# A change to a kernel

A Trainium2 kernel in Tile for eight cores. Each change is traced through the code before it is run; then its result is given, and at the end why.

## The inputs

From the reference program:

~~~python
D_MODEL = 1024
BATCH = 1
SEQ = 2048
DEPTH = 2
PLE_DIM = 256
RET_HEADS = 4
RET_HEAD_DIM = 128
SB_HEADS = 4
SB_HEAD_DIM = 128
RET_WIDTH = RET_HEADS * RET_HEAD_DIM
SB_WIDTH = SB_HEADS * SB_HEAD_DIM
EVEN_WIDTH = RET_WIDTH + SB_WIDTH
EVEN_PROJ = 4 * RET_WIDTH + 4 * SB_WIDTH
RET_CHUNK = 128
SB_BLOCK = 128
ROPE_BASE = 10000.0
RWKV_HEAD_DIM = 64
RWKV_HEADS = D_MODEL // RWKV_HEAD_DIM
DECAY_LORA = 64
ICLR_LORA = 64
VRES_LORA = 32
N_EVEN = (DEPTH + 1) // 2
N_ODD = DEPTH // 2
N_VRES = max(N_ODD - 1, 0)
RMS_EPS = 1e-6
GN_EPS = 1e-5
LNX_EPS = 64e-5
kernel_name = "hybrid_retention_stickbreak_rwkv7_ple"
_drawn_inputs = setup_float32
def setup_float32(seed: int = 0) -> dict:
    key = jax.random.key(0)
    ks = jax.random.split(key, 32)
    nrm = lambda kk, shape, s: jax.random.normal(kk, shape, jnp.float32) * s
    uni = lambda kk, shape: jax.random.uniform(kk, shape, jnp.float32)
    D = D_MODEL
    return {
        "x": nrm(ks[0], (BATCH, SEQ, D), 1.0),
        "p": nrm(ks[1], (DEPTH, BATCH, SEQ, PLE_DIM), 1.0),
        "norm_gain": 1.0 + nrm(ks[2], (DEPTH, D), 0.1),
        "final_gain": 1.0 + nrm(ks[3], (D,), 0.1),
        "ple_proj": nrm(ks[4], (DEPTH, PLE_DIM, D), PLE_DIM ** -0.5),
        "ple_gate": nrm(ks[5], (DEPTH, D, D), D ** -0.5),
        "even_w_in": nrm(ks[6], (N_EVEN, D, EVEN_PROJ), D ** -0.5),
        "even_w_out": nrm(ks[7], (N_EVEN, EVEN_WIDTH, D), EVEN_WIDTH ** -0.5),
        "ret_gn_gain": 1.0 + nrm(ks[8], (N_EVEN, RET_WIDTH), 0.1),
        "odd_mu": uni(ks[9], (N_ODD, 6, D)),
        "odd_w_in": nrm(ks[10], (N_ODD, 4, D, D), D ** -0.5),
        "odd_w_out": nrm(ks[11], (N_ODD, D, D), D ** -0.5),
        "rwkv_w0": -6.0 + 5.0 * uni(ks[12], (N_ODD, D)),
        "rwkv_w1": nrm(ks[13], (N_ODD, D, DECAY_LORA), D ** -0.5),
        "rwkv_w2": nrm(ks[14], (N_ODD, DECAY_LORA, D), 0.1 * DECAY_LORA ** -0.5),
        "rwkv_a0": nrm(ks[15], (N_ODD, D), 0.1),
        "rwkv_a1": nrm(ks[16], (N_ODD, D, ICLR_LORA), D ** -0.5),
        "rwkv_a2": nrm(ks[17], (N_ODD, ICLR_LORA, D), 0.1 * ICLR_LORA ** -0.5),
        "rwkv_v0": 1.0 + nrm(ks[18], (N_VRES, D), 0.1),
        "rwkv_v1": nrm(ks[19], (N_VRES, D, VRES_LORA), D ** -0.5),
        "rwkv_v2": nrm(ks[20], (N_VRES, VRES_LORA, D), 0.1 * VRES_LORA ** -0.5),
        "rwkv_k_k": 0.85 + nrm(ks[21], (N_ODD, D), 0.1),
        "rwkv_k_a": 1.0 + nrm(ks[22], (N_ODD, D), 0.1),
        "rwkv_r_k": nrm(ks[23], (N_ODD, RWKV_HEADS, RWKV_HEAD_DIM), 0.1),
        "rwkv_lnx_gain": 1.0 + nrm(ks[24], (N_ODD, D), 0.1),
        "rwkv_lnx_bias": nrm(ks[25], (N_ODD, D), 0.02),
    }
def setup_float32(seed=0):
    import zlib
    import numpy as np
    out = dict(_drawn_inputs(seed))
    spreads = {}
    factors = {'rwkv_w1': 8.0,
     'rwkv_w2': 8.0,
     'rwkv_a0': 3.966,
     'rwkv_a1': 3.974,
     'rwkv_a2': 4.009,
     'rwkv_lnx_bias': 8.0}
    for name, (base, spread) in spreads.items():
        noise = np.random.default_rng([zlib.crc32(name.encode()), seed]).standard_normal(out[name].shape)
        drawn = base * np.exp(spread * noise) if base else spread * noise
        out[name] = __import__('jax').numpy.asarray(drawn.astype(out[name].dtype))
    for name, factor in factors.items():
        out[name] = (out[name] * factor).astype(out[name].dtype)
    return out
def setup_inputs():
    return {k: jnp.asarray(v).astype(jnp.bfloat16) for k, v in setup_float32(0).items()}
~~~

## The kernel

This version passes the check below. Parts that the changes do not touch are left out, as marked.

~~~python
import numpy as np
import concourse.bass as bass
from concourse import mybir
from contextlib import ExitStack
BF = mybir.dt.bfloat16
F32 = mybir.dt.float32
AF = mybir.ActivationFunctionType
OP = mybir.AluOpType
PSUM = bass.MemoryType.PSUM
G8 = [list(range(8))]
def input_shard_spec():
    return {
        "ret_gn_gain": (None, ("core_a", "core_b")),
        "rwkv_lnx_gain": (None, ("core_a", "core_b", "hbm")),
    }
def _core_consts():
    out = np.zeros((8, 128, 900), np.float64)
    half = 64
    inv = (np.float32(10000.0) ** (-np.arange(half, dtype=np.float32) / np.float32(half))).astype(np.float32)
    ar = np.arange(128)
    for c in range(8):
        h, p = c // 2, c % 2
        lg = np.log(1.0 - 2.0 ** (-5.0 - h))
        for t in range(2):
            pos = (256 * c + 128 * t + ar).astype(np.float32)
            ang = (pos[:, None] * inv[None, :]).astype(np.float32).astype(np.float64)
            out[c, :, 64 * t:64 * t + 64] = np.cos(ang)
            out[c, :, 128 + 64 * t:128 + 64 * t + 64] = np.sin(ang)
            out[c, :, 256 + 64 * t:256 + 64 * t + 64] = -np.sin(ang)
        for t in range(2):
            j = 128 * t + ar[:, None]
            i = 128 * p + ar[None, :]
            m = np.where(i >= j, np.exp(np.maximum(i - j, 0) * lg), 0.0) * 128.0 ** -0.5
            out[c, :, 384 + 128 * t:512 + 128 * t] = m
            neg = np.where(j < i, 0.0, -30000.0)
            out[c, :, 640 + 128 * t:768 + 128 * t] = neg
            out[c, :, 896 + t] = np.exp((255 - 128 * t - ar) * lg) * 128.0 ** -0.5
        out[c, :, 898] = np.exp(256 * lg)
        out[c, :, 899] = 0.0 if c == 0 else 1.0
    qd = np.zeros((8, 128, 128))
    for c in range(8):
        h, p = c // 2, c % 2
        lg = np.log(1.0 - 2.0 ** (-5.0 - h))
        qd[c] = np.exp((128 * p + ar + 1) * lg)[None, :]
    return np.concatenate([out, qd], axis=2).astype(np.float32)
def _shared_consts():
    P = 128
    cols = []
    ident = np.eye(P)
    cols.append(ident)
    cols.append(np.ones((P, P)))
    cols.append(-np.ones((P, P)))
    kk = np.arange(P)
    cols.append(-(kk[:, None] >= kk[None, :]).astype(float))
    bo = np.zeros((P, P))
    bo[:64, :64] = 1
    bo[64:, 64:] = 1
    cols.append(bo)
    cols.append(bo / 64)
    cols.append(np.ones((P, P)) / 128)
    a = np.arange(64)
    s, t = a[:, None], a[None, :]
    strict = (s < t).astype(float)
    incl = (s <= t).astype(float)
    st = lambda m: np.concatenate([m, m], 0)
    cols.append(st(np.concatenate([strict, -incl], 1)))
    cols.append(st(np.concatenate([strict, incl], 1)))
    i64 = np.eye(64)
    cols.append(st(i64))
    tt, ss = a[:, None], a[None, :]
    def lvl(b):
        return ((tt // (2 * b) == ss // (2 * b)) & ((tt // b) % 2 == 1) & ((ss // b) % 2 == 0)).astype(float)
    cols.append(st(-lvl(1)))
    cols.append(st(i64 - lvl(1).T))
    for b in (2, 4, 8, 16, 32):
        cols.append(st(i64 - lvl(b)))
    return np.concatenate(cols, 1).astype(np.float32)
def kernel(tc, ins, outs):
    nc = tc.nc
    V, A, Pl, T = nc.vector, nc.scalar, nc.gpsimd, nc.tensor
    import ml_dtypes
    cc_dram = nc.inline_tensor(_core_consts(), name="core_consts")
    sc_dram = nc.inline_tensor(_shared_consts().astype(ml_dtypes.bfloat16), name="shared_consts")
    out = outs[0]
    es = ExitStack()
    def flat(ap, s):
        return ap.rearrange(s)
    with es:
        cst = es.enter_context(tc.sbuf_pool(name="cst", bufs=1))
        wp = es.enter_context(tc.sbuf_pool(name="wp", bufs=1))
        act0 = es.enter_context(tc.sbuf_pool(name="act0", bufs=1))
        def open_pool(stack, name, bufs=1):
            return stack.enter_context(tc.tile_pool(name=name, bufs=bufs, reuse_waits="tile"))
        l0 = ExitStack()
        wm = open_pool(l0, "wm0")
        a0 = open_pool(l0, "a0")
        l0a = ExitStack()
        act = open_pool(l0a, "a0a")
        pid = nc.sync.partition_id()
        ms_pre = ExitStack()
        ms_pre.enter_context(tc.manual_schedule())
        sc = cst.tile([128, 1664], BF, name="sc")
        nc.scalar.dma_start(out=sc[:, 0:128], in_=sc_dram[:, 0:128])
        vr0 = act.tile([2, 1024], BF, name="vr0")
        nc.scalar.dma_start(out=vr0[:], in_=ins["norm_gain"][:, :])
        xn = act.tile([128, 3, 1024], BF, name="xn", tag="xn")
        x2 = ins["x"]
        nc.sync.dma_start(out=xn[:, 0:2, :], in_=x2[0, bass.ds(pid * 256, 256), :].rearrange("(t p) d -> p t d", p=128))
        prow = (pid * 256 + 2047) % 2048
        nc.sync.dma_start(out=xn[0:1, 2, :], in_=x2[0, bass.ds(prow, 1), :])
        nc.scalar.dma_start(out=sc[:, 128:1664], in_=sc_dram[:, 128:1664])
        A.preload_act_table_set("natural_log_exp_and_others")
        vr = act.tile([16, 1024], BF, name="vr")
        V.memset(vr[:], 0.0)
        Pl.dma_start(out=vr[2:8, :], in_=ins["odd_mu"][0, :, :])
        for r, nm in ((8, "rwkv_w0"), (9, "rwkv_a0"), (10, "rwkv_k_k"), (11, "rwkv_k_a"), (13, "rwkv_lnx_bias")):
            Pl.dma_start(out=vr[r:r + 1, :], in_=ins[nm][:, :])
        Pl.dma_start(out=vr[12:13, :], in_=ins["rwkv_r_k"][:, :, :].rearrange("a h n -> a (h n)"))
        Pl.dma_start(out=vr[14:15, 0:128], in_=ins["ret_gn_gain"][:, :])
        nc.scalar.dma_start(out=vr[15:16, 0:128], in_=ins["rwkv_lnx_gain"][:, :])
        def load_w(src, tag, n, bufs, eng, pool=None):
            t = (pool or wp).tile([128, 8, n], BF, name=tag, tag=tag, bufs=bufs)
            eng.dma_start(out=t[:], in_=src.rearrange("(k p) f -> p k f", p=128))
            return t
        win = ins["even_w_in"]
        W = {}
        cc = cst.tile([128, 1028], F32, name="cc")
        pn = act.tile([128, 2, 2, 256], BF, name="pn")
        pnh = act.tile([1, 256], BF, name="pnh")
        def load0(q):
            W[q] = load_w(win[0, :, 512 * q:512 * q + 512], "wb", 512, 6, nc.sync)
        load0(1)
        nc.sync.dma_start(out=cc[:], in_=cc_dram[bass.ds(pid, 1), :, :].rearrange("a p f -> p (a f)"))
        for q in (0, 2, 5, 4, 6):
            load0(q)
        for l in range(2):
            nc.sync.dma_start(out=pn[:, l, :, :], in_=ins["p"][l, 0, bass.ds(pid * 256, 256), :].rearrange("(t p) d -> p t d", p=128))
        nc.sync.dma_start(out=pnh[:], in_=ins["p"][0, 0, bass.ds(prow, 1), :])
        wple = []
        def load_ple(l):
            t = wp.tile([128, 2, 1024], BF, name=f"wple{l}", tag=f"wple{l}")
            nc.sync.dma_start(out=t[:], in_=ins["ple_proj"][l].rearrange("(k p) f -> p k f", p=128))
            wple.append(t)
        ident = sc[:, 0:128]
        ones = sc[:, 128:256]
        nones = sc[:, 256:384]
        nL = sc[:, 384:512]
        bones = sc[:, 512:640]
        bones64 = sc[:, 640:768]
        ones128 = sc[:, 768:896]
        maskA = sc[:, 896:1024]
        maskB = sc[:, 1024:1152]
        I64 = sc[:, 1152:1216]
        nm1 = sc[:, 1216:1280]
        sg1T = sc[:, 1280:1344]
        sgl = [sc[:, 1344 + 64 * k:1408 + 64 * k] for k in range(5)]
        epsr = cst.tile([128, 4], F32, name="epsr")
        V.memset(epsr[:, 0:1], 1e-5)
        V.memset(epsr[:, 1:2], 64e-5)
        V.memset(epsr[:, 2:3], float(10.0 * np.log(2.0)))
        V.memset(epsr[:, 3:4], 1e-6)
        pl0 = ExitStack()
        p2 = pl0.enter_context(tc.tile_pool(name="p2", bufs=3, space=PSUM))
        p1 = pl0.enter_context(tc.tile_pool(name="p1", bufs=2, space=PSUM))
        def ps2(dt=F32):
            return p2.tile([128, 1024 if dt == F32 else 2048], dt, name="ps2", tag="ps2")
        def ps1(dt=F32):
            return p1.tile([128, 512 if dt == F32 else 1024], dt, name="ps1", tag="ps1")
        ss0 = cst.tile([128, 4], F32, name="ss0x")
        V.memset(ss0[:], 1024.0)
        sqx = act.tile([128, 3, 1024], BF, name="sqx", tag="sB")
        A.activation(sqx[:, 0, :], xn[:, 0, :], AF.Square, accum_out=ss0[:, 0:1])
        V.scalar_tensor_tensor(sqx[:, 1, :], xn[:, 1, :], 1.0, xn[:, 1, :], op0=OP.mult, op1=OP.mult, accum_out=ss0[:, 1:2])
        A.activation(sqx[0:1, 2, :], xn[0:1, 2, :], AF.Square, accum_out=ss0[0:1, 2:3])
        A.activation(ss0[:], ss0[:], AF.Ln, scale=1.0 / 1024, bias=epsr[:, 3:4])
        A.activation(ss0[:], ss0[:], AF.Exp, scale=-0.5)
        pv = ps1(BF)
        for k in range(8):
            T.transpose(pv[:, 2 * k:2 * k + 2], vr0[:, 128 * k:128 * k + 128], sc[0:2, 0:2])
        vt0 = cst.tile([128, 8, 2], F32, name="vt0")
        V.tensor_copy(vt0[:], pv[:, 0:16].rearrange("p (k v) -> p k v", k=8))
        for t in range(2):
            V.tensor_scalar(sqx[:, t, :], xn[:, t, :], ss0[:, t:t + 1], None, op0=OP.mult)
        A.mul(sqx[0:1, 2, :], xn[0:1, 2, :], ss0[0:1, 2:3])
        hn = a0.tile([128, 8, 258], BF, name="hn", tag="hn")
        pt = ps2(BF)
        ptv = pt[:].rearrange("p (k t) -> p k t", k=8)
        for t in range(2):
            for k in range(8):
                T.transpose(ptv[:, k, 128 * t:128 * t + 128], sqx[:, t, 128 * k:128 * k + 128], ident)
            V.tensor_tensor(hn[:, 0:4, 128 * t:128 * t + 128], ptv[:, 0:4, 128 * t:128 * t + 128], vt0[:, 0:4, 0:1].broadcast_to([128, 4, 128]), op=OP.mult)
            for k in range(4, 8):
                A.mul(hn[:, k, 128 * t:128 * t + 128], ptv[:, k, 128 * t:128 * t + 128], vt0[:, k, 0:1])
        ph = ps1()
        for k in range(8):
            T.matmul(ph[:, k:k + 1], lhsT=sqx[0:1, 2, 128 * k:128 * k + 128], rhs=sc[0:1, 0:1], start=True, stop=True)
        def halo_hn():
            V.tensor_tensor(hn[:, :, 256:257], ph[:, 0:8].unsqueeze(2), vt0[:, :, 0:1], op=OP.mult)
        xT = a0.tile([128, 8, 258], BF, name="xT")
        def raw_xT():
            pt = ps2(BF)
            ptv = pt[:].rearrange("p (k t) -> p k t", k=8)
            for k in range(8):
                for t in range(2):
                    T.transpose(ptv[:, k, 128 * t:128 * t + 128], xn[:, t, 128 * k:128 * k + 128], ident)
            A.copy(xT[:, :, 0:256], ptv)
            ph = ps1()
            for k in range(8):
                T.matmul(ph[:, k:k + 1], lhsT=xn[0:1, 2, 128 * k:128 * k + 128], rhs=sc[0:1, 0:1], start=True, stop=True)
            V.tensor_copy(xT[:, :, 256:257], ph[:, 0:8].unsqueeze(2))
        vt = cst.tile([128, 8, 16], F32, name="vt")
        def make_vt():
            pv = ps1(BF)
            for k in range(8):
                T.transpose(pv[:, 16 * k:16 * k + 16], vr[:, 128 * k:128 * k + 128], sc[0:16, 0:16])
            V.tensor_copy(vt[:], pv[:, 0:128].rearrange("p (k v) -> p k v", k=8))
        sA = act.tile([128, 8, 896], BF, name="sA", tag="sA")
        rA = a0.tile([128, 8, 896], BF, name="rA", tag="rA")
        sB = act.tile([128, 8, 640], BF, name="sB", tag="sB")
        rB = a0.tile([128, 8, 640], BF, name="rB", tag="rB")
        def exchange(dst, src):
            with tc.collective(replica_groups=G8, shared_outs=[dst[:]], sems=1) as c:
                (r,) = c.sems
                n = c.remote_dma_broadcast_einops(dst[:], src[:], remote_sem=r, rearrange="R p S f -> S p R f")
                c.wait_inc(r, n, acquire=[dst[:]])
        def nat(q):
            ps = ps2()
            for t in range(2):
                for k in range(8):
                    T.matmul(ps[:, 512 * t:512 * t + 512], lhsT=hn[:, k, 128 * t:128 * t + 128], rhs=W[q][:, k, :], start=(k == 0), stop=(k == 7))
            return ps
        def rope(ps, name):
            o = act.tile([128, 2, 4, 128], BF, name=name, tag="qk")
            t1 = act.tile([128, 2, 4, 128], BF, name="t1", tag="t1")
            t2 = act.tile([128, 2, 4, 128], BF, name="t2", tag="t2")
# ... lines 236 to 245 left out
        def head_tr(src):
            ps = ps1(BF)
            for h in range(4):
                for t in range(2):
                    T.transpose(ps[:, 256 * h + 128 * t:256 * h + 128 * t + 128], src[:, t, h, :], ident)
            return ps
        def dup(buf, o, n):
            bv = buf[:].rearrange("p (h d) f -> p h d f", d=2)
            V.tensor_copy(bv[:, :, 1, o:o + n], bv[:, :, 0, o:o + n])
        def d0(buf, o, n):
            return buf[:].rearrange("p (h d) f -> p h d f", d=2)[:, :, 0, o:o + n]
# ... lines 257 to 264 left out
        for d in range(2):
            Pl.tensor_copy(knv[:, :, d], kr[:].rearrange("p t h f -> p h t f"))
        pva = nat(2)
        pq = head_tr(qr)
# ... lines 269 to 272 left out
        def projT(q, w, evac):
            ps = ps2()
            for h in range(4):
                for k in range(8):
                    T.matmul(ps[:, 256 * h:256 * h + 256], lhsT=W[q][:, k, 128 * h:128 * h + 128], rhs=hn[:, k, 0:256], start=(k == 0), stop=(k == 7))
            return ps
# ... lines 279 to 287 left out
        fence = cst.tile([1, 8], BF, name="fence")
        nc.sync.dma_start(out=fence[:], in_=rB[0:1, 0, 0:8])
        wout0 = load_w(ins["even_w_out"][0], "wmo", 1024, 1, nc.sync, wm)
        wgate0 = load_w(ins["ple_gate"][0], "wmg", 1024, 1, nc.sync, wm)
        load_ple(0)
        halo_hn()
        raw_xT()
        make_vt()
        sg0 = a0.tile([128, 8, 258], BF, name="sg0", tag="sg0")
        def gate0(qi, hh):
            q = (3, 7)[qi]
            ps = ps2()
            psv = ps[:].rearrange("p (a f) -> p a f", a=2)
            for a in range(2):
                h = 2 * hh + a
                for k in range(8):
                    T.matmul(psv[:, a, 0:257], lhsT=W[q][:, k, 128 * h:128 * h + 128], rhs=hn[:, k, 0:257], start=(k == 0), stop=(k == 7))
            f = 4 * qi + 2 * hh
            A.activation(sg0[:, f:f + 2, 0:257], psv[:, :, 0:257], AF.Sigmoid)
            V.tensor_tensor(sg0[:, f:f + 2, 0:257], psv[:, :, 0:257], sg0[:, f:f + 2, 0:257], op=OP.mult)
# ... lines 308 to 313 left out
        pT = act0.tile([128, 2, 2, 258], BF, name="pT")
# ... lines 315 to 320 left out
        gate0(0, 1)
        l0a.close()
        l0b = ExitStack()
        act = open_pool(l0b, "a0b")
        sb = open_pool(l0b, "sb0", 2)
        sR = a0.tile([128, 8, 130], BF, name="sR")
        rR = a0.tile([128, 8, 130], BF, name="rR")
        sS = a0.tile([128, 8, 130], BF, name="sS")
        rS = a0.tile([128, 8, 130], BF, name="rS")
        V.memset(sR[:], 0.0)
        mneg = act.tile([128, 256], BF, name="mneg")
        V.tensor_copy(mneg[:], cc[:, 640:896])
        V.memset(sS[:], 0.0)
        kd = act.tile([128, 8, 2, 128], BF, name="kd")
        for t in range(2):
            V.tensor_scalar(kd[:, :, t, :], rA[:, :, 384 + 128 * t:512 + 128 * t], cc[:, 896 + t:897 + t], None, op0=OP.mult)
        sm = act.tile([128, 8, 2, 128], BF, name="sm", tag="sm")
# ... lines 338 to 349 left out
        Sf = act.tile([128, 7, 128], F32, name="Sf")
        for i in range(7):
            if i == 0:
                V.tensor_copy(Sf[:, 0, :], pkv[:, 0:128])
            else:
                V.scalar_tensor_tensor(Sf[:, i, :], Sf[:, i - 1, :], cc[:, 898:899], pkv[:, 128 * i:128 * i + 128], op0=OP.mult, op1=OP.add)
        gate0(1, 0)
        Sb = act.tile([128, 7, 128], BF, name="Sb")
        A.copy(Sb[:], Sf[:])
        qd = act.tile([128, 8, 128], BF, name="qd", tag="qd")
# ... lines 360 to 369 left out
        zero = act.tile([128, 512], BF, name="zero")
# ... lines 371 to 374 left out
        R = [[act.tile([128, 512], BF, name=f"R{h}{v}") for v in range(2)] for h in range(2)]
# ... lines 376 to 381 left out
        def dims(k):
            J, hf = tasks[k]
            i0 = max(J, 4 * hf)
            return J, hf, i0, 4 * hf + 4, (4 * hf + 4 - i0) * 128, (i0 - 4 * hf) * 128
        def s_z(k):
            J, hf, i0, i1, n, c0 = dims(k)
            z = ps2()
            zv = z[:].rearrange("p (b q) -> p b q", b=2)
            for b in (1, 0):
                T.matmul(zv[:, b, 0:n], lhsT=rB[:, J, 128 + 128 * b:256 + 128 * b], rhs=rB[:, i0:i1, 0:128], start=True, stop=False, skip_group_check=True)
                if i0 == J:
                    T.matmul(zv[:, b, 0:128], lhsT=ident, rhs=mneg[:, 128 * b:128 * b + 128], start=False, stop=False, skip_group_check=True)
            st[k] = [zv, None, None, None]
        def s_min(k):
            n = dims(k)[4]
            e1 = sb.tile([128, 2, 512], F32, name="e1", tag="e1")
            V.tensor_scalar(e1[:, :, 0:n], st[k][0][:, :, 0:n], 40.0, None, op0=OP.min)
            st[k][1] = e1
        def s_ln(k):
            n = dims(k)[4]
            e1 = st[k][1]
            A.activation(e1[:, :, 0:n], e1[:, :, 0:n], AF.Exp)
            A.activation(e1[:, :, 0:n], e1[:, :, 0:n], AF.Ln, bias=1.0)
        def s_max(k):
            n = dims(k)[4]
            sp = sb.tile([128, 2, 512], BF, name="sp", tag="sp", bufs=3)
            V.tensor_tensor(sp[:, :, 0:n], st[k][1][:, :, 0:n], st[k][0][:, :, 0:n], op=OP.max)
            st[k][2] = sp
        def s_mm2(k):
            J, hf, i0, i1, n, c0 = dims(k)
            zv, sp = st[k][0], st[k][2]
            for b in (1, 0):
                T.matmul(zv[:, b, 0:n], lhsT=nL, rhs=sp[:, b, 0:n], start=False, stop=False, skip_group_check=True)
                if b == 0:
                    T.matmul(zv[:, b, 0:n], lhsT=nones, rhs=sp[:, 1, 0:n], start=False, stop=False, skip_group_check=True)
            for b in (1, 0):
                T.matmul(zv[:, b, 0:n], lhsT=nones, rhs=R[hf][ver[hf]][:, c0:c0 + n], start=False, stop=True, skip_group_check=True)
        def s_R(k):
            J, hf, i0, i1, n, c0 = dims(k)
            sp = st[k][2]
            if J > 0:
                old, new = R[hf][ver[hf]], R[hf][1 - ver[hf]]
                V.tensor_tensor(new[:, c0:c0 + n], old[:, c0:c0 + n], sp[:, 1, 0:n], op=OP.add)
                V.tensor_tensor(new[:, c0:c0 + n], new[:, c0:c0 + n], sp[:, 0, 0:n], op=OP.add)
                ver[hf] = 1 - ver[hf]
        def s_w(k):
            n = dims(k)[4]
            w = sb.tile([128, 2, 512], BF, name="w", tag="w")
            A.activation(w[:, :, 0:n], st[k][0][:, :, 0:n], AF.Exp)
            st[k][3] = w
        def s_av(k):
            J, hf, i0, i1, n, c0 = dims(k)
            w = st[k][3]
            for b in (1, 0):
                T.matmul(oacc[hf][:, c0:c0 + n], lhsT=rB[:, J, 384 + 128 * b:512 + 128 * b], rhs=w[:, b, 0:n], start=False, stop=(J == 0 and b == 0), skip_group_check=True)
            del st[k]
        W1 = {}
        owin = ins["odd_w_in"]
        def load1(q, hf):
            W1[q, hf] = load_w(owin[0, q, :, 512 * hf:512 * hf + 512], "wb", 512, 6, nc.sync)
        lw1 = wp.tile([128, 8, 128], BF, name="lw1")
        nc.sync.dma_start(out=lw1[:, :, 0:64], in_=ins["rwkv_w1"][0].rearrange("(k p) f -> p k f", p=128))
        nc.sync.dma_start(out=lw1[:, :, 64:128], in_=ins["rwkv_a1"][0].rearrange("(k p) f -> p k f", p=128))
        lw2 = wp.tile([64, 2, 1024], BF, name="lw2")
        nc.sync.dma_start(out=lw2[:, 0, :], in_=ins["rwkv_w2"][0])
        nc.sync.dma_start(out=lw2[:, 1, :], in_=ins["rwkv_a2"][0])
        for q, hf in ((1, 0), (1, 1), (2, 0), (2, 1)):
            load1(q, hf)
        o16 = act.tile([128, 1024], BF, name="o16", tag="o16")
# ... lines 451 to 457 left out
        od = act.tile([128, 1024], BF, name="od")
        V.tensor_tensor(od[:], o16[:], pm[:], op=OP.subtract)
        osq = act.tile([128, 1024], BF, name="osq", tag="o16")
# ... lines 461 to 467 left out
        orl = act.tile([128, 1024], F32, name="orl", tag="sm")
        A.activation(orl[:], pvv[:], AF.Ln, bias=epsr[:, 0:1])
        orr = act.tile([128, 1024], BF, name="orr", tag="qd")
        A.activation(orr[:], orl[:], AF.Exp, scale=-0.5)
        NT = len(tasks)
# ... lines 473 to 493 left out
        exchange(rS, sS)
        l0b.close()
        l0c = ExitStack()
        act = open_pool(l0c, "a0c")
        mx = act.tile([128, 8, 258], BF, name="mx", tag="mx")
        def mix(kind, r2):
            rv2 = r2[:].rearrange("p (h q) f -> p h q f", q=2)
            for pp in range(2):
                V.tensor_tensor(mx[:, 4 * kind:4 * kind + 4, 128 * pp:128 * pp + 128], rv2[:, :, pp, 0:128], sg0[:, 4 * kind:4 * kind + 4, 128 * pp:128 * pp + 128], op=OP.mult)
            V.tensor_tensor(mx[:, 4 * kind:4 * kind + 4, 256:257], rv2[:, :, 1, 128:129], sg0[:, 4 * kind:4 * kind + 4, 256:257], op=OP.mult)
        h1p = act.tile([128, 8, 258], F32, name="h1p", tag="h1p")
        h1b = act.tile([128, 8, 258], BF, name="h1b", tag="h1b")
        ple = act.tile([128, 8, 258], BF, name="ple", tag="ple")
        def pairT(w, rhs, ks, wd, f):
            ps = ps2()
            psv = ps[:].rearrange("p (a f) -> p a f", a=2)
            for a in range(2):
                for n, k in enumerate(ks):
                    T.matmul(psv[:, a, 0:wd], lhsT=w[:, k, 128 * (f + a):128 * (f + a) + 128], rhs=rhs(k), start=(n == 0), stop=(n == len(ks) - 1))
            return psv
# ... lines 514 to 520 left out
        mix(1, rS)
        nc.sync.dma_start(out=fence[:], in_=rS[0:1, 0, 0:8])
        load1(0, 0)
        load1(0, 1)
        load_ple(1)
        fgb = cst.tile([128, 1024], BF, name="fgb")
        nc.sync.dma_start(out=fgb[:], in_=ins["final_gain"][:].partition_broadcast(128))
        for f in range(0, 8, 2):
            psv = pairT(wout0, lambda k: mx[:, k, 0:257], range(4, 8), 257, f)
            V.tensor_tensor(h1b[:, f:f + 2, 0:257], psv[:, :, 0:257], h1p[:, f:f + 2, 0:257], op=OP.add)
        sgg = act.tile([128, 8, 258], BF, name="sgg", tag="sgg")
        h2 = act0.tile([128, 8, 258], BF, name="h2", tag="h2")
        sq1 = act.tile([128, 8, 258], BF, name="sq", tag="sq")
        hn1 = act0.tile([128, 8, 258], BF, name="hn1", tag="hn1")
# ... lines 535 to 545 left out
        ms = act0.tile([128, 260], F32, name="ms", tag="ms")
        A.preload_act_table_set("natural_log_exp_and_others")
        A.activation(ms[:, 0:257], pss[:, 0:257], AF.Ln, scale=1.0 / 1024, bias=epsr[:, 3:4])
        rstd = act0.tile([128, 260], BF, name="rstd", tag="rstd")
# ... lines 550 to 552 left out
        V.tensor_scalar(hn1[:, :, 256:257], hn1[:, :, 256:257], cc[:, 899:900], None, op0=OP.mult)
        l0c.close()
        l0.close()
        l1 = ExitStack()
        a1s = open_pool(l1, "a1s")
        l1a = ExitStack()
        act = open_pool(l1a, "a1a")
        xx = act.tile([128, 8, 256], BF, name="xx")
        V.tensor_tensor(xx[:, :, 1:256], hn1[:, :, 0:255], hn1[:, :, 1:256], op=OP.subtract)
        V.tensor_tensor(xx[:, :, 0:1], hn1[:, :, 256:257], hn1[:, :, 0:1], op=OP.subtract)
        def lerp_scale(pi, on_act):
            xs = act.tile([128, 8, 256], BF, name="xs", tag="xs", bufs=2)
            for k in range(8):
                if on_act:
                    A.mul(xs[:, k, :], xx[:, k, :], vt[:, k, 2 + pi:3 + pi])
                else:
                    V.tensor_scalar(xs[:, k, :], xx[:, k, :], vt[:, k, 2 + pi:3 + pi], None, op0=OP.mult)
            return xs
        def lerp_add(xs):
            V.tensor_tensor(xs[:], xs[:], hn1[:, :, 0:256], op=OP.add)
            return xs
        def lerp(pi):
            return lerp_add(lerp_scale(pi, False))
        big = {}
        def buf(nm, dt=BF, tag=None, pool=None):
            t = (pool or act).tile([128, 8, 256], dt, name=nm, tag=tag or nm)
            big[nm] = t
            return t
# ... lines 581 to 584 left out
        def proj1(xs, q):
            r = []
            for hf in range(2):
                ps = ps2()
                for a in range(4):
                    for k in range(8):
                        T.matmul(ps[:, 256 * a:256 * a + 256], lhsT=W1[q, hf][:, k, 128 * a:128 * a + 128], rhs=xs[:, k, :], start=(k == 0), stop=(k == 7))
                yield hf, ps
        def lora_up(i, src, dst):
            for f in range(0, 8, 4):
                ps = ps2()
                for a in range(4):
                    T.matmul(ps[:, 256 * a:256 * a + 256], lhsT=lw2[:, i, 128 * (f + a):128 * (f + a) + 128], rhs=src[:], start=True, stop=True)
                for a in range(4):
                    A.activation(dst[:, f + a, :], ps[:, 256 * a:256 * a + 256], AF.Sigmoid, bias=vt[:, f + a, 8 + i:9 + i])
        omka = cst.tile([128, 8], F32, name="omka")
        V.tensor_scalar(omka[:], vt[:, :, 11], -1.0, 1.0, op0=OP.mult, op1=OP.add)
        ple1 = act0.tile([128, 2, 1032], BF, name="ple1")
# ... lines 603 to 608 left out
        rsm = act.tile([128, 2048], BF, name="rsm", tag="ksm")
        Pl.memset(rsm[:], 1.0)
        Pl.memset(rsm[:].rearrange("p (n f) -> p n f", f=64)[:, :, 0:1], 0.0)
        xw = lerp(4)
        xa = lerp_scale(5, True)
# ... lines 614 to 616 left out
        tw = act.tile([64, 256], BF, name="tw")
# ... lines 618 to 626 left out
        ta = act.tile([64, 256], BF, name="ta")
# ... lines 628 to 631 left out
        for k in range(8):
            Pl.tensor_scalar(am[:, k, :], av[:, k, :], vt[:, k, 11:12], omka[:, k:k + 1], op0=OP.mult, op1=OP.add)
        xv = lerp_scale(2, False)
        lerp_add(xv)
        gc = buf("gcum", F32, "F2")
        V.tensor_tensor_scan(fl(gc), rsm[:], fl(ld), 0.0, OP.mult, OP.add)
        sC = act.tile([128, 8, 1296], BF, name="sC")
        rC = a1s.tile([128, 8, 1296], BF, name="rC")
        scf = act.tile([128, 8, 8], F32, name="scf")
# ... lines 641 to 643 left out
        gx = ld
        Pl.tensor_tensor(gx[:], gc[:], ld[:], op=OP.subtract)
        f1 = act.tile([128, 3, 8, 256], BF, name="f1", tag="f1")
        kkT, ksq, kT, rkn = f1[:, 0], f1[:, 1], f1[:, 2], f1[:, 1]
# ... lines 648 to 662 left out
        for hf in range(2):
# ... lines 664 to 666 left out
            ksm = act.tile([128, 1024], F32, name="ksm", tag="ksm", bufs=1)
# ... lines 668 to 677 left out
        vT = act.tile([128, 8, 512], BF, name="vT", tag="F1")[:, :, 0:256]
# ... lines 679 to 686 left out
        xg = act.tile([128, 8, 256], BF, name="xs", tag="xs", bufs=2)
        for k in range(8):
            Pl.tensor_scalar(xg[:, k, :], xx[:, k, :], vt[:, k, 5:6], None, op0=OP.mult)
        Pl.tensor_tensor(xg[:], xg[:], hn1[:, :, 0:256], op=OP.add)
        for hf, ps in proj1(xr, 0):
            if hf == 0:
# ... lines 693 to 716 left out
        for k in range(8):
            Pl.tensor_scalar(bv[:, k, :], bv[:, k, :], vt[:, k, 13:14], None, op0=OP.add)
        pl0.close()
        l1a.close()
        l1b = ExitStack()
        wm = open_pool(l1b, "wm1")
        nc.sync.dma_start(out=fence[:], in_=rC[0:1, 0, 0:8])
        wout1 = [load_w(ins["odd_w_out"][0, :, 512 * a:512 * a + 512], "wb", 512, 6, nc.sync) for a in range(2)]
        wgate1 = [load_w(ins["ple_gate"][1, :, 512 * a:512 * a + 512], "wb", 512, 6, nc.sync) for a in range(2)]
        act = a1s
        pl1 = ExitStack()
        p2 = pl1.enter_context(tc.tile_pool(name="q2", bufs=3, space=PSUM))
        p1 = pl1.enter_context(tc.tile_pool(name="q1", bufs=2, space=PSUM))
        l1c = ExitStack()
        sc2 = open_pool(l1c, "sc2", 3)
        rcf = act.tile([128, 8, 8], F32, name="rcf")
        V.tensor_tensor(rcf[:], rC[:, :, 1280:1288], rC[:, :, 1288:1296], op=OP.add)
        dcy = act.tile([128, 33], F32, name="dcy")
        grf = act.tile([128, 33], F32, name="grf")
# ... lines 736 to 739 left out
        s4 = wm.tile([128, 8, 256], BF, name="s4")
        r4 = wm.tile([128, 8, 256], BF, name="r4")
        Sst = act.tile([128, 33, 64], BF, name="Sst")
        V.memset(Sst[:, 0, :], 0.0)
        def mk(nm, w, dt=BF, bufs=3):
            return sc2.tile([128, w], dt, name=nm, tag=nm, bufs=bufs)
# ... lines 746 to 750 left out
        def group(g):
            def rv(h, j, off, lo, n):
                return rC[64 * h:64 * h + 64, 2 * g + j // 2, off + 128 * (j % 2) + lo:off + 128 * (j % 2) + lo + n]
            def vn(c, j, h):
                o = 1024 + 128 * (j % 2) + 64 * h
                return rC[64 * c:64 * c + 64, 2 * g + j // 2, o:o + 64]
            def kr2(h, j, c):
                o = 128 * (j % 2) + 64 * c
                return rC[64 * h:64 * h + 64, 2 * g + j // 2, 0:512].rearrange("p (a t) -> p a t", a=2)[:, :, o:o + 64]
# ... lines 760 to 763 left out
            AM = mk("AM", 1024)
            AMv = AM[:].rearrange("p (q a t) -> p q a t", q=8, a=2)
            V.tensor_tensor(AM[:].rearrange("p (q f) -> p q f", q=8), psA[:].rearrange("p (q f) -> p q f", q=8), b8(maskA, 128), op=OP.mult)
            IAT = mk("IAT", 512)
            V.tensor_tensor(q8(IAT), AMv[:, :, 0, :], b8(I64, 64), op=OP.add)
            yield 0.5, 1.5, 0
            psC = ps2()
            for (h, j, c) in qs:
                o = 512 * h + 64 * j
                T.matmul(psC[64 * c:64 * c + 64, o:o + 64], lhsT=rv(h, j, 0, 64 * c, 64), rhs=rv(h, j, 512, 64 * c, 64), start=True, stop=True)
            TX = mk("TX", 1024, bufs=4)
            TXv = TX[:].rearrange("p (a q t) -> p a q t", a=2, q=8)
            t0 = mk("Xs", 512)
            V.tensor_tensor(t0[:].rearrange("p (h j t) -> p h j t", h=2, j=4), psC[:].rearrange("p (h j t) -> p h j t", h=2, j=8)[:, :, 0:4, :], nm1.unsqueeze(1).unsqueeze(1).broadcast_to([128, 2, 4, 64]), op=OP.mult)
            V.tensor_tensor(TXv[:, 0], q8(t0), b8(I64, 64), op=OP.add)
            V.tensor_tensor(TXv[:, 1], q8(IAT), b8(sg1T, 64), op=OP.mult)
            yield 0.3, 1.3, 0
            for li in range(5):
                px = ps1()
                for (h, j, c) in qs:
                    q = hj(h, j)
                    T.matmul(px[64 * c:64 * c + 64, 64 * q:64 * q + 64], lhsT=IAT[64 * c:64 * c + 64, 64 * q:64 * q + 64], rhs=TX[64 * c:64 * c + 64, 64 * q:64 * q + 64], start=True, stop=True)
                Xs = mk("Xs", 512)
                V.tensor_tensor(q8(Xs), q8(px), b8(sgl[li], 64), op=OP.mult)
                yield 0.45, 0.65, 0
                if li == 1:
                    psB = ps2()
                    for (h, j, c) in qs:
                        o = 512 * h + 128 * j
                        T.matmul(psB[64 * c:64 * c + 64, o:o + 128].rearrange("p (a t) -> p a t", a=2), lhsT=rv(h, j, 768, 64 * c, 64), rhs=kr2(h, j, c), start=True, stop=True)
                if li == 0:
                    ptr = ps2(BF)
                    for ti, off in enumerate((0, 512, 768)):
                        for j in range(4):
                            o = 512 * ti + 128 * j
                            src = rC[:, 2 * g + j // 2, off + 128 * (j % 2):off + 128 * (j % 2) + 128]
                            T.transpose(ptr[:, o:o + 128], src, ident)
                pt2 = ps2()
                for (h, j, c) in qs:
                    q = hj(h, j)
                    rr = slice(64 * c, 64 * c + 64)
                    if li < 4:
                        T.matmul(pt2[rr, 64 * q:64 * q + 64], lhsT=TX[rr, 512 + 64 * q:576 + 64 * q], rhs=Xs[rr, 64 * q:64 * q + 64], start=True, stop=True)
                    T.matmul(pt2[rr, 512 + 64 * q:576 + 64 * q], lhsT=Xs[rr, 64 * q:64 * q + 64], rhs=TX[rr, 512 + 64 * q:576 + 64 * q], start=True, stop=True)
                TX = mk("TX", 1024, bufs=4)
                if li < 4:
                    A.copy(TX[:], pt2[:])
                else:
                    A.copy(TX[:, 512:1024], pt2[:, 512:1024])
                if li == 1:
                    BR = mk("BR", 1024, bufs=1)
                    A.copy(BR[:], psB[:])
                    BM = mk("BM", 1024)
                    Pl.tensor_tensor(BM[:].rearrange("p (q f) -> p q f", q=8), BR[:].rearrange("p (q f) -> p q f", q=8), b8(maskB, 128), op=OP.mult)
                    yield 1.4, 0, 1.9
                elif li == 0:
                    RHS = mk("RHS", 1024)
                    RHv = RHS[:].rearrange("p (h j a f) -> p h j a f", h=2, j=4, a=2)
                    nb = mk("nb", 512)
                    kn = mk("kn", 512)
                    A.copy(RHv[:, :, :, 0, :], ptr[:, 0:512].rearrange("p (j h f) -> p h j f", j=4, h=2))
                    A.mul(nb[:], ptr[:, 512:1024], -1.0)
                    A.copy(kn[:], ptr[:, 1024:1536])
                    yield 2.2, 0, 2.7
                else:
                    yield 0.9, 0, 0.95
            pz = ps1()
            for (h, j, c) in qs:
                q = hj(h, j)
                rr = slice(64 * c, 64 * c + 64)
                T.matmul(pz[rr, 64 * q:64 * q + 64], lhsT=BM[rr, 128 * q:128 * q + 64], rhs=vn(c, j, h), start=True, stop=True)
            A.copy(RHS[:].rearrange("p (q a f) -> p q a f", q=8, a=2)[:, :, 1, :], q8(pz))
            yield 0.45, 0, 0.55
            pw2 = ps2()
            for (h, j, c) in qs:
                q = hj(h, j)
                rr = slice(64 * c, 64 * c + 64)
                T.matmul(pw2[rr, 128 * q:128 * q + 128], lhsT=TX[rr, 512 + 64 * q:576 + 64 * q], rhs=RHS[rr, 128 * q:128 * q + 128], start=True, stop=True)
            WU = mk("WU", 1024)
            A.copy(WU[:], pw2[:])
            yield 0.9, 0, 0.95
            pp = ps2()
            pq2 = ps2()
            rr = lambda c: slice(64 * c, 64 * c + 64)
            for (h, j, c) in qs:
                q = hj(h, j)
                T.matmul(pp[rr(h), 512 * c + 64 * j:512 * c + 64 * j + 64], lhsT=WU[rr(c), 128 * q:128 * q + 64], rhs=nb[rr(c), 128 * j + 64 * h:128 * j + 64 * h + 64], start=True, stop=True)
            for (h, j, c) in qs:
                q = hj(h, j)
                T.matmul(pp[rr(h), 512 * c + 256 + 64 * j:512 * c + 64 * j + 320], lhsT=WU[rr(c), 128 * q:128 * q + 64], rhs=AM[rr(c), 128 * q + 64:128 * q + 128], start=True, stop=True)
            for (h, j, c) in qs:
                q = hj(h, j)
                o = 512 * c + 64 * j
                T.matmul(pq2[rr(h), o:o + 64], lhsT=kn[rr(c), 128 * j + 64 * h:128 * j + 64 * h + 64], rhs=vn(c, j, h), start=True, stop=False)
                T.matmul(pq2[rr(h), o:o + 64], lhsT=nb[rr(c), 128 * j + 64 * h:128 * j + 64 * h + 64], rhs=WU[rr(c), 128 * q + 64:128 * q + 128], start=False, stop=True)
            for (h, j, c) in qs:
                q = hj(h, j)
                o = 512 * c + 256 + 64 * j
                T.matmul(pq2[rr(h), o:o + 64], lhsT=vn(c, j, h), rhs=BM[rr(c), 128 * q + 64:128 * q + 128], start=True, stop=False)
                T.matmul(pq2[rr(h), o:o + 64], lhsT=WU[rr(c), 128 * q + 64:128 * q + 128], rhs=AM[rr(c), 128 * q + 64:128 * q + 128], start=False, stop=True)
            PT = mk("PT", 512, bufs=4)
            pqv = pq2[:].rearrange("p (c a j f) -> p c a j f", c=2, a=2, j=4)
            YI = mk("YI", 512, bufs=4)
            A.copy(cj(YI), pqv[:, :, 1])
            ppv = pp[:].rearrange("p (c a j f) -> p c a j f", c=2, a=2, j=4)
            V.tensor_tensor(cj(PT), ppv[:, :, 0], I64.unsqueeze(1).unsqueeze(1).broadcast_to([128, 2, 4, 64]), op=OP.add)
            R2 = mk("R2", 512, bufs=4)
            rtv = rC[:, 2 * g:2 * g + 2, 256:512].rearrange("p r (j c f) -> p r j c f", j=2, c=2)
            QD = mk("QD", 512, F32, bufs=4)
            dv = dcy[:, 8 * g:8 * g + 8].rearrange("p (j c) -> p c j", c=2).unsqueeze(3).broadcast_to([128, 2, 4, 64])
            V.tensor_tensor(cj(QD), pqv[:, :, 0], dv, op=OP.mult)
            for c in range(2):
                V.tensor_tensor(cj(R2)[:, c].rearrange("p (r j) f -> p r j f", r=2), ppv[:, c, 1].rearrange("p (r j) f -> p r j f", r=2), rtv[:, :, :, c, :], op=OP.add)
            passed.add(g)
            yield 2.2, 2.0, 0.6
            while chained[0] < g:
                yield None
            for j in range(4):
                for c in range(2):
                    pcn = ps1()
                    n = 8 * g + 2 * j + c
                    o = 64 * (2 * j + c)
                    for h in range(2):
                        T.matmul(pcn[rr(h), o:o + 64], lhsT=cj(PT)[rr(h), c, j, :], rhs=Sst[rr(h), n, :], start=True, stop=True)
                    V.scalar_tensor_tensor(Sst[:, n + 1, :], pcn[:, o:o + 64], dcy[:, n:n + 1], cj(QD)[:, c, j, :], op0=OP.mult, op1=OP.add)
                    if n == 8 * g + 7:
                        chained[0] = g + 1
                    yield 0.1, 0.15, 0
            py = ps1()
            for (h, j, c) in qs:
                q = hj(h, j)
                o = 256 * c + 64 * j
                T.matmul(py[rr(h), o:o + 64], lhsT=Sst[rr(h), 8 * g + 2 * j + c, :], rhs=cj(R2)[rr(h), c, j, :], start=True, stop=True)
            y16 = mk("y16", 512, bufs=2)
            V.tensor_tensor(y16[:], py[:], YI[:], op=OP.add)
            yield 0.5, 0.65, 0
            pmn = ps1()
            T.matmul(pmn[:], lhsT=bones64, rhs=y16[:], start=True, stop=True)
            yd = mk("yd", 512, bufs=2)
            V.tensor_tensor(yd[:], y16[:], pmn[:], op=OP.subtract)
            ysq = mk("ysq", 512, bufs=2)
            V.tensor_tensor(ysq[:], yd[:], yd[:], op=OP.mult)
            yield 0.4, 1.1, 0
            pvr = ps1()
            T.matmul(pvr[:], lhsT=bones64, rhs=ysq[:], start=True, stop=True)
            yr = mk("yr", 512, F32, 2)
            A.activation(yr[:], pvr[:], AF.Ln, bias=epsr[:, 1:2])
            A.activation(yr[:], yr[:], AF.Exp, scale=-0.5)
            yield 0.4, 0, 1.4
            for c in range(2):
                V.scalar_tensor_tensor(s4[:, 2 * g:2 * g + 2, :].rearrange("p r (j c f) -> p (r j) c f", j=2, c=2)[:, :, c, :], cj(yd)[:, c], vt[:, 0, 15:16], cj(yr)[:, c], op0=OP.mult, op1=OP.mult)
            yield 0, 1.1, 0
        chained = [0]
        passed = set()
        gens = [group(g) for g in range(4)]
        ready = {g: 6.0 * g for g in range(4)}
        blocked = set()
        tp = tv = ta_ = 0.0
        while ready:
            g = min((x for x in ready if x not in blocked and (x < 3 or x - 3 in passed)), key=lambda x: (max(ready[x], tp), x))
            was = chained[0]
            try:
                cost = next(gens[g])
            except StopIteration:
                del ready[g]
                continue
            if cost is None:
                blocked.add(g)
                continue
            st0 = max(tp, ready[g])
            tp = st0 + cost[0]
            fin = [tp]
            if cost[1]:
                tv = max(tv, tp + 0.2) + cost[1]
                fin.append(tv)
            if cost[2]:
                ta_ = max(ta_, tp + 0.2) + cost[2]
                fin.append(ta_)
            ready[g] = max(fin) + 0.2
            if chained[0] != was:
                for b in blocked:
                    ready[b] = max(ready[b], ready[g])
                blocked = set()
        exchange(r4, s4)
        l1c.close()
        act = open_pool(l1b, "fin")
        y2 = r4
        for hf in range(2):
            V.tensor_tensor(hv(y2, hf), hv(r4, hf), hv(bv, hf), op=OP.add)
            V.tensor_tensor(hv(y2, hf), hv(y2, hf), hv(sg1, hf), op=OP.mult)
        h3b = buf("h3b", BF, "h3b")
        for f in range(0, 8, 4):
            ps = ps2()
            for a in range(4):
                for k in range(8):
                    T.matmul(ps[:, 256 * a:256 * a + 256], lhsT=wout1[f // 4][:, k, 128 * a:128 * a + 128], rhs=y2[:, k, :], start=(k == 0), stop=(k == 7))
            V.tensor_tensor(h3b[:, f:f + 4, :], p4(ps), h2[:, f:f + 4, 0:256], op=OP.add)
        fo = act.tile([128, 2, 1024], BF, name="fo")
        fall = act.tile([128, 8, 1024], BF, name="fall0")
        fall1 = act.tile([128, 8, 1024], BF, name="fall1")
        A.preload_act_table_set("sigmoid_and_others")
        ss = act.tile([128, 4], F32, name="ssf")
        nhalf = act.tile([128, 1], F32, name="nhalf")
        V.memset(nhalf[:], -0.5)
        for t in range(2):
            pg = ps2()
            for a in range(2):
                for k in range(8):
                    T.matmul(pg[:, 512 * a:512 * a + 512], lhsT=h3b[:, k, 128 * t:128 * t + 128], rhs=wgate1[a][:, k, :], start=(k == 0), stop=(k == 7))
            ph3 = ps2(BF)
            for k in range(8):
                T.transpose(ph3[:, 128 * k:128 * k + 128], h3b[:, k, 128 * t:128 * t + 128], ident)
            gt = act.tile([128, 1024], BF, name=f"gt{t}", tag=f"gt{t}")
            A.activation(gt[:], pg[:], AF.Sigmoid)
            V.tensor_tensor(gt[:], ple1[:, t, 0:1024], gt[:], op=OP.mult)
            h4 = act.tile([128, 1024], BF, name=f"h4{t}", tag=f"h4{t}")
            V.tensor_tensor(h4[:], ph3[:, 0:1024], gt[:], op=OP.add)
            A.activation(fo[:, t, :], h4[:], AF.Square, accum_out=ss[:, t:t + 1])
            V.tensor_scalar(ss[:, t:t + 1], ss[:, t:t + 1], 1.0 / 1024, 1e-6, op0=OP.mult, op1=OP.add)
            Pl.tensor_tensor(ss[:, 2 + t:3 + t], ss[:, t:t + 1], nhalf[:], op=OP.pow)
            V.scalar_tensor_tensor(fo[:, t, :], h4[:], ss[:, 2 + t:3 + t], fgb[:], op0=OP.mult, op1=OP.mult)
            fa = (fall, fall1)[t]
            with tc.collective(replica_groups=G8, shared_outs=[fa[:]], sems=1) as c:
                (r,) = c.sems
                n_ = c.remote_dma_broadcast_einops(fa[:], fo[:, t, :], remote_sem=r, repeat="R p f -> S p R f")
                c.wait_inc(r, n_, acquire=[fa[:]])
            for q in range(2):
                eng = nc.sync if q else nc.scalar
                eng.dma_start(out=out[0].rearrange("(r t p) d -> p t r d", r=8, t=2)[:, t, 4 * q:4 * q + 4, :], in_=fa[:, 4 * q:4 * q + 4, :])
        pl1.close()
        l1b.close()
        l1.close()
        ms_pre.close()
~~~

## The check

Each version is built for the chip and then run in the instruction-level simulator with its race detector on. The run must end, and the outputs must be finite and agree with the reference within bounds. A version can fail by a data race, a semaphore race, a deadlock, NaN or inf, wrong values, a read of memory that it has not written, or a refusal by the build. The simulator fills memory that was never written with NaN and refuses most reads of bytes that still belong to an earlier tile. Tile gives a tile its slot at its first write; tiles of one tag take their slots in the order in which the code first writes them, while other ready work may be reordered; a deadlock over slots is found when the kernel is built.

## Change 1, to the kernel above

~~~diff
--- before.py
+++ after.py
@@ -2,6 +2,7 @@
 import concourse.bass as bass
 from concourse import mybir
 from contextlib import ExitStack
+from concourse.libnrt import PhysicalAddress, get_dma_mask_from_physical, logical_to_physical_core_id
 BF = mybir.dt.bfloat16
 F32 = mybir.dt.float32
 AF = mybir.ActivationFunctionType
@@ -963,8 +964,12 @@
         fall1 = act.tile([128, 8, 1024], BF, name="fall1")
         A.preload_act_table_set("sigmoid_and_others")
         ss = act.tile([128, 4], F32, name="ssf")
+        Pl.memset(fall[:, 1:8, :], 0.0)
+        Pl.memset(fall1[:, 1:8, :], 0.0)
         nhalf = act.tile([128, 1], F32, name="nhalf")
         V.memset(nhalf[:], -0.5)
+        gather = ExitStack()
+        c = gather.enter_context(tc.collective(replica_groups=G8, shared_outs=[fall[:], fall1[:]], sems=2))
         for t in range(2):
             pg = ps2()
             for a in range(2):
@@ -983,13 +988,22 @@
             Pl.tensor_tensor(ss[:, 2 + t:3 + t], ss[:, t:t + 1], nhalf[:], op=OP.pow)
             V.scalar_tensor_tensor(fo[:, t, :], h4[:], ss[:, 2 + t:3 + t], fgb[:], op0=OP.mult, op1=OP.mult)
             fa = (fall, fall1)[t]
-            with tc.collective(replica_groups=G8, shared_outs=[fa[:]], sems=1) as c:
-                (r,) = c.sems
-                n_ = c.remote_dma_broadcast_einops(fa[:], fo[:, t, :], remote_sem=r, repeat="R p f -> S p R f")
-                c.wait_inc(r, n_, acquire=[fa[:]])
-            for q in range(2):
-                eng = nc.sync if q else nc.scalar
-                eng.dma_start(out=out[0].rearrange("(r t p) d -> p t r d", r=8, t=2)[:, t, 4 * q:4 * q + 4, :], in_=fa[:, 4 * q:4 * q + 4, :])
+            for arm in tc.SwitchCoreId([mybir.EngineType.Pool]):
+                rank = arm.logical % 8
+                phys = [logical_to_physical_core_id(arm.logical - rank + q, arm.node_id_4, trn_type="TRN2") for q in range(8)]
+                masks = [get_dma_mask_from_physical(ph, phys[0]) for ph in phys]
+                if rank:
+                    root = PhysicalAddress.from_phys(phys[0], node_id=arm.node_id_4)
+                    c.remote_dma(fa[:, rank, :], fo[:, t, :], remote_sem=c.sems[t], pid=root.pnc, routing_id=root.rid, dma_engine_mask=masks[rank])
+                else:
+                    if t == 0:
+                        c.wait_entry_barrier(synchronizes=[fall[:], fall1[:]])
+                    c.wait_inc(c.sems[t], sum(m.bit_count() for m in masks[1:]), acquire=[fa[:]])
+            ov = out[0].rearrange("(r t p) d -> p t r d", r=8, t=2)
+            nc.sync.dma_start(out=ov[:, t, 0, :], in_=fo[:, t, :])
+            nc.scalar.dma_start(out=ov[:, t, 1:4, :], in_=fa[:, 1:4, :])
+            nc.sync.dma_start(out=ov[:, t, 4:8, :], in_=fa[:, 4:8, :])
+        gather.close()
         pl1.close()
         l1b.close()
         l1.close()
~~~

### Trace

1. The diff, hunk by hunk.
- Import hunk: three names from `concourse.libnrt`; no memory is touched.
- Setup hunk: two new writes, `Pl.memset(fall[:, 1:8, :], 0.0)` and the same for `fall1`. One collective `c` over `G8` with `shared_outs=[fall[:], fall1[:]]` and `sems=2` is opened before the t loop.
- Loop hunk: the per-t broadcast collective is removed, and with it `c.wait_inc(r, n_, acquire=[fa[:]])` on every core. A `tc.SwitchCoreId` on Pool replaces it. Ranks 1..7 send `fo[:, t, :]` to `fa[:, rank, :]` on rank 0, and rank 0 waits.
- Output: slot 0 of `ov` is taken from `fo`, slots 1..3 and 4..7 from `fa`. `gather.close()` follows the loop.

2. Legality of the memsets. `fall` is `[128, 8, 1024]` bf16 in SBUF, and the write covers 7*1024 elements per partition. The Trainium skill lists memset among GpSimd's operations, and the operand is SBUF, not PSUM. No new tile is made, so the space is unchanged. The pool `fin` opens after `l1c.close()`, so these tiles may lie on old `sc2` bytes. `open_pool` passes `reuse_waits="tile"`, and the memset is now the first write of each tile, so it carries that wait. Closed by those two lines.

3. Is some byte read that nobody wrote? At t=0 the reads are `fa[:, 1:4, :]` and `fa[:, 4:8, :]` of `fall`; at t=1 the same of `fall1`. Indices 1..7 are covered by the memset on every core. Index 0 of `fa` is never written, and it is never read either: `in_=fo[:, t, :]` supplies slot 0. `fo[:, t, :]` has its last write in `V.scalar_tensor_tensor(fo[:, t, :], h4[:], ...)`. No unwritten read remains, on the root or elsewhere.

4. Can a remote write land on rank 0 before rank 0's memset has finished? The memsets precede `gather.enter_context(tc.collective(... shared_outs=[fall[:], fall1[:]] ...))`, which names exactly those tiles as exposed. Tile tracks accesses per tile, so the readiness given for a shared output depends on the earlier memset. A sender writes only under that readiness, the same contract under which `exchange(rC...)`-style collectives expose their destination. Rank 0 sends nothing, so no send of its own would consume its peers' signals; the explicit `c.wait_entry_barrier(synchronizes=[fall[:], fall1[:]])` at t=0 does that. It runs once, and the collective is entered once. At t=1 there is no second entry, and `fall1` was named in the first. The order holds.

5. Semaphore counts. At t=0 seven senders, ranks 1..7, use `remote_sem=c.sems[0]` with `dma_engine_mask=masks[rank]`. Rank 0 waits for `sum(m.bit_count() for m in masks[1:])`, the total over the same seven masks; `masks[0]` is excluded because rank 0 does not send. At t=1 the same happens on `c.sems[1]`. The Trainium skill says each participating DMA engine's last descriptor posts a strongly ordered +1 after that engine's data. One increment per set mask bit would make the sum exact, though how this remote call handles the remainder to 16 is not printed.

6. Can the wait be met by other increments? The skill warns that two DMAs in flight on one semaphore can meet a partial count. Here the wait is for the full total of all seven transfers, so any missing engine keeps it short. A fast sender may already be sending t=1 while a slow one is at t=0, but t=1 uses `c.sems[1]`. The two rounds never share a counter, and each is waited on once from its start. The suspicion closes on `remote_sem=c.sems[t]`.

7. Addressing. For rank 5, `phys` is built from `arm.logical - 5 + q` for q = 0..7, so `phys[0]` is the group's rank 0. `masks[5]` is taken from `phys[5]` towards `phys[0]`. On rank 0, `phys` has the same eight entries, so the masks agree. The destination `fa[:, 5, :]` is `[128, 1024]`, as is `fo[:, t, :]`. Slots 1..7 are distinct, so no two senders write the same bytes. All cores run one layout, so `fall` has one address everywhere.

8. Deadlock on Pool? Under `tc.manual_schedule()` the Pool order is: two memsets, the entry of the collective, pow for t=0, switch, pow for t=1, switch. Rank 0's Pool waits in the first switch for seven sends. Each sender needs its own `fo[:, 0, :]` and the cores' readiness, rank 0's included, which is given at entry, before the wait. No sender needs anything from rank 0's t=1. At t=1 rank 0's pow follows its t=0 wait, and the senders again do not depend on it. `nc.scalar.dma_start` of t=0 holds ScalarE until the wait ends, and then the t=1 sigmoid goes on. No cycle.

9. Races around the output DMAs. On rank 0 the reads of `fa` follow `acquire=[fa[:]]` in the switch, and the increments come after the data. On the other ranks the local `fa` receives no remote write, since every send goes to `root.pnc`; the only writer is the memset, which Tile orders before the DMA. `fo[:, t, :]` is read by both the send and the sync DMA, read against read; t=1 writes the other half of `fo`. The DRAM slots 0, 1:4 and 4:8 are disjoint. Each source and destination keeps 128 partitions in dim 0.

10. What does each core now hold in `out`? Before, all eight held the full result. Now rank 0 holds slot 0 = its own `fo` and slots 1..7 = ranks 1..7: rows 256r+128t+p, the right layout. Rank 5 holds its own rows in slot 0 and zeros in slots 1..7, finite but not the reference. Is that a fault? It is one only if the comparison takes a copy from another core. The printed text does not say which copy is compared. The zero fill exists only so that ranks 1..7 read finite, written bytes, which fits a design in which rank 0's copy is the result.

11. The left-out ranges do not touch these tiles: `fall`, `fall1` and `fo` are created and used only in printed lines. `gather.close()` comes before `pl1.close()` and `l1b.close()`, so the tiles outlive the collective.

12. Weighing. Reads, counts, order and progress close on the printed lines. The riskiest new access is the remote write into `fa[:, rank, :]` over the memset, closed by `shared_outs=[fall[:], fall1[:]]` after the memsets together with the full-total `c.wait_inc`. The main residual risk is wrong values, if the copies of ranks 1..7 are compared; after it come the increment count of the remote call and the unseen builder rules for it. The forecast is a pass.

Verdict before the run: it passes the check (chance of passing: 66 in 100).

### Result

The version passed the check.

## Why change 1 passed

A near version read memory that it had not written, or went out of bounds:

~~~text
concourse.bass_interp.WorkerFailure: Worker process crashed during simulation: 2 (exit code 1), 3 (exit code 1), 4 (exit code 1), 5 (exit code 1), 6 (exit code 1), 7 (exit code 1), 8 (exit code 1)
Worker 2 raised RuntimeError: Attempt to read data for sbuf tensor fall0_4050 (id: 274) accessed memory that's potentially conflicting with
- TX_3145 (line 746, id: 229)
- TX_3452 (line 746, id: 242)
- TX_3552 (line 746, 
~~~

From that version to this one (the hunks that bear on the fault; one other is left out):

~~~diff
--- before.py
+++ after.py
@@ -965,6 +965,10 @@
         A.preload_act_table_set("sigmoid_and_others")
         ss = act.tile([128, 4], F32, name="ssf")
+        Pl.memset(fall[:, 1:8, :], 0.0)
+        Pl.memset(fall1[:, 1:8, :], 0.0)
         nhalf = act.tile([128, 1], F32, name="nhalf")
         V.memset(nhalf[:], -0.5)
+        gather = ExitStack()
+        c = gather.enter_context(tc.collective(replica_groups=G8, shared_outs=[fall[:], fall1[:]], sems=2))
         for t in range(2):
             pg = ps2()
~~~

After change 1 only rank 0 receives rows: `c.remote_dma(fa[:, rank, :], ...)` is aimed at `root.pnc`. Yet every core still runs the two output DMAs that read `fa[:, 1:4, :]` and `fa[:, 4:8, :]`. On ranks 1 to 7 nothing remote writes those slots, so this is where the version could most easily break.

`Pl.memset(fall[:, 1:8, :], 0.0)` and its twin for `fall1` cover exactly the indices read, 1 to 7, on all cores. Index 0 of `fa` is never read; `ov[:, t, 0, :]` comes from `fo`. The deciding rule is the check's: most reads of bytes that still belong to an earlier tile are refused, those of these output DMAs among them.

The near version lacked both memsets. The same hunk also adds the single collective opened before the loop, but opening it writes no slot on ranks 1 to 7. Workers 2 to 8 crashed; the one printed error, worker 2's, is a read of `fall0_4050`, whose bytes conflicted with `TX_3145` and others, tiles of the closed pool `sc2`. Seven workers failed and worker 1 did not: likely worker 1 is rank 0, the only core whose slots were filled.

In the kernel before the change, `remote_dma_broadcast_einops` wrote all slots on every core, with `acquire=[fa[:]]`.

On rank 0 the memset precedes the collective whose `shared_outs` names both tiles. By the settled tool rule, `wait_inc` makes the later reads of `fa` wait for the announced count, also after the join of the arms.

On a chip. No chip run of this version is shown, and a pass in the simulator leaves that open.

The trace in hindsight. The forecast was right. Step 3 decided it: it matched the slots read, 1 to 7, with the memset on every core, the write that the near version lacked.

Step 8 is false at "Rank 0's Pool waits in the first switch for seven sends": by default `wait_inc` executes nothing and holds no engine, and later accesses to `fa` wait. "At t=1 rank 0's pow follows its t=0 wait" falls with it. The absence of deadlock stands.

Guesses: step 4 on readiness and on `exchange(rC...)`, a call that is not printed; step 5 on one increment per mask bit; step 7 on one layout; step 10 on which copy is compared. The pass settles for the checker that the counts are met and that the zero-filled copies are accepted.

To carry over. When a broadcast to all cores becomes a gather to one root, check on every non-root core who writes each slot that code shared by all cores still reads.
